# A change to a kernel

A Trainium2 kernel in raw Bass. Each change is traced through the code before it is run; then its result is given, and at the end why.

## The inputs

From the reference program:

~~~python
D_MODEL = 1024
BATCH = 1
SEQ = 512
DEPTH = 1
CTX_LEN = 256
GRID_W = 64
HEAD_DIM = 128
N_Q_HEADS = D_MODEL // HEAD_DIM
N_KV_HEADS = N_Q_HEADS // 4
GQA_GROUP = N_Q_HEADS // N_KV_HEADS
ROPE_AXIS_DIM = HEAD_DIM // 2
ROPE_THETA = 10000.0
Q_BLOCK = 128
CONV_DIM = D_MODEL
CONV_WIDTH = 31
PEER_HEADS = 8
PEER_N_KEYS = 128
PEER_EXPERTS = PEER_N_KEYS * PEER_N_KEYS
PEER_TOPK = 16
PEER_KEY_DIM = 256
PEER_HALF = PEER_KEY_DIM // 2
PEER_CHUNK = 128
N_MOD = 6
EPS = 1e-6
Q_W = N_Q_HEADS * HEAD_DIM
KV_W = N_KV_HEADS * HEAD_DIM
IN_SPLITS = (Q_W, Q_W + KV_W, Q_W + 2 * KV_W, Q_W + 2 * KV_W + 2 * CONV_DIM, Q_W + 2 * KV_W + 2 * CONV_DIM + D_MODEL)
IN_W = IN_SPLITS[-1] + D_MODEL
N_MIXERS = 4
HEAD_DIM_2 = 64
N_Q_HEADS_2 = D_MODEL // HEAD_DIM_2
N_KV_HEADS_2 = 4
GQA_GROUP_2 = N_Q_HEADS_2 // N_KV_HEADS_2
ATTN_Q_DIM = N_Q_HEADS_2 * HEAD_DIM_2
ATTN_KV_DIM = N_KV_HEADS_2 * HEAD_DIM_2
ATTN_IN_DIM = ATTN_Q_DIM + 2 * ATTN_KV_DIM
SWA_WINDOW = 128
def setup_inputs(seed=0):
    out = dict(first_inputs(seed))
    for name, value in second_inputs(seed + 1).items():
        if name != "x":
            out[name + "_2"] = value
    return out
def setup_inputs(seed=0):
    import zlib
    import numpy as np
    out = dict(_drawn_inputs(seed))
    spreads = {}
    factors = {'ctx': 4.949,
     'b_mod': 3.969,
     'norm1_g': 2.966,
     'q_norm_g': 8.0,
     'k_norm_g': 8.0,
     'conv_b': 8.0,
     'conv_ln_g': 3.062,
     'conv_ln_b': 8.0,
     'norm_mix_2': 5.83,
     'norm_ffn_2': 4.054,
     'swa_sinks_2': 30.808}
    for name, (base, spread) in spreads.items():
        noise = np.random.default_rng([zlib.crc32(name.encode()), seed]).standard_normal(out[name].shape)
        drawn = base * np.exp(spread * noise) if base else spread * noise
        out[name] = __import__('jax').numpy.asarray(drawn.astype(out[name].dtype))
    for name, factor in factors.items():
        out[name] = (out[name] * factor).astype(out[name].dtype)
    return out
~~~

## The kernel

This version passes the check below. Parts that the changes do not touch are left out, as marked.

~~~python
from contextlib import ExitStack
import concourse.bass as bass
from concourse import mybir
F32 = mybir.dt.float32
F32R = mybir.dt.float32r
BF16 = mybir.dt.bfloat16
U32 = mybir.dt.uint32
ACT = mybir.ActivationFunctionType
ALU = mybir.AluOpType
AX = mybir.AxisListType
P = 128
D = 1024
KT = D // P
T = 512
TT = T // P
# ... lines 16 to 24 left out
TOPK = 16
NK = 128
NH2, HD2 = 16, 64
FF = 2816
FT = FF // P
# ... lines 30 to 34 left out
MOD_RING = RAW_SLOTS
U = MOD1
KV = U + 2 * KT
# ... lines 38 to 42 left out
WQ = WO + KT
EU = WQ + HP
EV = EU + NK
SW = EV + NK
SO = SW + 12
GU = SO + KT
DN = GU + 2 * FT
PANELS = DN + FT
TOPS_AT = (17, 29, 41, 54, 68, 83, 98, 114)
# ... lines 52 to 58 stand in the diff
ND = DT * P
PICKS = PH * TOPK
VS = 8
AHEAD = 28
PACE_AT = 22
LAG = 3
SMALL = {}
_at = 0
for _name, _n in (("b_mod", MOD_N), ("norm1", KT), ("norm2", KT), ("final1", KT), ("conv_w", KT * TAPS),
                  ("conv_b", KT), ("ln_g", KT), ("ln_b", KT), ("q_g", 1), ("k_g", 1), ("mix", KT), ("ffn", KT),
                  ("final2", KT), ("c", 2 * KT), ("sinks", NH2), ("slopes", NH2), ("ident", P), ("ones", P),
# ... lines 70 to 103 left out
A_TK = A_IJ + 64 * TOPK
# ... lines 105 to 117 left out
A_DIST = A_V2 + TT * 2 * P
A_S2 = A_DIST + 2 * 256
# ... lines 120 to 124 left out
def build(nc, panels, mod2_d, small, xT_d, ctxT_d, rope_d, keys_d, dist_d, w_d, ge_d, out):
    with ExitStack() as ctx:
# ... lines 127 to 131 left out
        raw = sb("raw", [P, RAW, D])
        whi = sb("whi", [P, SPLIT, D], F32R)
        wlo = sb("wlo", [P, SPLIT, D], F32R)
        a_hi = sb("a_hi", [P, KT, T], F32R)
        a_lo = sb("a_lo", [P, KT, T], F32R)
        b_hi = sb("b_hi", [P, KT, T], F32R)
        b_lo = sb("b_lo", [P, KT, T], F32R)
# ... lines 139 to 148 left out
        rstd = sb("rstd", [P, T])
        nt = sb("nt", [P, 2, T])
        ar = sb("ar", [P, ARENA])
        ps = ctx.enter_context(nc.psum_tensor("ps", [P, 8, T], F32))
        def area(at, *dims):
            n = 1
            for d in dims:
                n *= d
            v = ar[:, at:at + n]
            if len(dims) == 2:
                v = v.rearrange("p (a b) -> p a b", a=dims[0])
            elif len(dims) == 3:
                v = v.rearrange("p (a b c) -> p a b c", a=dims[0], b=dims[1])
            return v
        def col(name, i=0, n=1):
            at = SMALL[name][0] + i
            return sm[:, at:at + n]
        ident, ones, perm = col("ident", 0, P), col("ones", 0, P), col("perm", 0, P)
# ... lines 167 to 169 left out
        landed = [sem(f"landed{i}") for i in range(RAW)]
        hi_ready = sem("hi_ready")
        lo_ready = sem("lo_ready")
        used = sem("used")
        bank_done = sem("bank_done")
        bank_free = sem("bank_free")
# ... lines 176 to 180 left out
        sq_ready, sq_used, rt_ready, rstd_ready, nt_ready, nhi_ready, h_ready = sems(
# ... lines 182 to 203 left out
        z_ready, zhi_ready, zlo_ready, y_done, y1_ready, fold_g, fold_s = sems("z_ready zhi_ready zlo_ready y_done y1_ready fold_g fold_s")
        v2_feat, v2_turned, v2_done = sems("v2_feat v2_turned v2_done")
        sc2, bias_ready, bias2, mx2, nmx2, e2, snk2, den2, rec2, pn2, pt2, ptc2, pv2, ohi2, o2 = sems(
# ... lines 207 to 234 left out
        keys = area(A_KEYS, HP, P)
        q_key = area(A_QK, 2, T)
        offs, vals = area(A_OFF, T).bitcast(U32), area(A_VAL, T)
        ge_slot = area(A_GE, 4, T)
        v_rows = area(A_VROW, VS, D)
        w_pick, g_pick = area(A_CW, PICKS), area(A_CW + PICKS, PICKS)
        y_rows = nt[:, :, :].rearrange("p a t -> p (a t)")
        picks_made = []
        w_ring, ge_ring, z = area(A_WR, 4, T), area(A_GR, 4, T), area(A_Z, 2, T)
        q2 = area(A_Q2, 8, T)
        k2 = area(A_K2, 2, T)
        v2 = area(A_V2, TT, 2 * P)
        v2_feat_sb = area(A_S2, 2, T)
        dist = area(A_DIST, 2, 256)
        s2 = area(A_S2, 6, 1024)
        bias = area(A_BIAS, NH2, 256)
        p2T = area(A_PT2, 6, 512)
        hid = area(A_FF, FT, T)
        rstd1 = area(A_R1, T)
# ... lines 254 to 259 stand in the diff
            return g - U if g < EV else g - U - NK
        ROUNDS = 1 + (MOD_RING - MOD1) // RAW
        block = ctx.enter_context(nc.Block())
        @block.sync
        def _(sp):
            sp.dma_start(sm[:, :], small).then_inc(small_in, 16)
            def load(g, u):
                sp.dma_start(raw[:, u, :], panels[g]).then_inc(landed[u], 16)
            def load_dyn(i, g0, u):
                sp.wait_ge(lo_ready, i * 4 + (g0 + u - RAW + 1 - U))
                send(i, g0, u)
            def send(i, g0, u):
                sp.dma_start(raw[:, (g0 + u) % RAW, :],
                             panels[bass.ds(i * 4 + (g0 + u), 1)].rearrange("a p n -> (a p) n")).then_inc(landed[(g0 + u) % RAW], 16)
            sp.dma_start(x[:, :, :], xT_d).then_inc(x_in, 16)
            for u in range(RAW):
                load(u, u)
            def load_mod(h):
                at = slice(MOD_RING + h * RAW, MOD_RING + (h + 1) * RAW)
                sp.dma_start(mod_panels[:, h * RAW:(h + 1) * RAW, :], panels[at].rearrange("a p n -> p a n")).then_inc(mod_in[h], 16)
            load_mod(1)
            load_mod(0)
            for u in range(RAW):
                if u == 2:
                    load_mod(2)
                sp.wait_ge(used, u + 1)
                load(U + u, u)
            sp.dma_start(x_ctx, ctxT_d).then_inc(ctx_in, 16)
# ... lines 288 to 292 left out
            sp.wait_ge(h_ready, 2 * KT)
            sp.dma_start(area(A_COS, 2, T), rope_d).then_inc(rope_in, 16)
# ... lines 295 to 297 left out
            sp.wait_ge(zeros_ready, 1)
            for n in range(ZEROS):
                rows_ = slice(n * NK // ZEROS, (n + 1) * NK // ZEROS)
                sp.dma_start(w_d[rows_, :, 0:ND].rearrange("i j t -> j i t"),
                             rstd[:, 0:ND].unsqueeze(1).to_broadcast([P, NK // ZEROS, ND])).then_inc(zero_out, 16)
# ... lines 303 to 305 left out
            def load_mod2(n, slot):
                sp.dma_start(mod2_ring[:, slot, :], mod2_d[bass.ds(n, 1)].rearrange("a p n -> (a p) n")).then_inc(mod2_in[slot], 16)
            sp.wait_ge(o_ready, NH + 2)
            for n in range(RAW):
                load_mod2(n, n)
            def next_mod2(pair):
                sp.wait_ge(folds2, (pair - 1) * KT)
# ... lines 313 to 324 left out
            sp.wait_ge(h_ready, 3 * KT)
            sp.dma_start(keys, keys_d).then_inc(keys_in, 16)
# ... lines 327 to 329 left out
            def load_wg(i, u):
                sp.dma_start(w_ring[:, u, 0:ND], w_d[bass.ds(i * 4 + u, 1), :, 0:ND].rearrange("a p n -> (a p) n")).then_inc(wg_in[u], 16)
                sp.dma_start(ge_ring[:, u, 0:ND], ge_d[bass.ds(i * 4 + u, 1), :, 0:ND].rearrange("a p n -> (a p) n")).then_inc(wg_in[u], 16)
            for done in scattered:
                sp.wait_ge(done, 16 * PH * TOPK)
            for u in range(4):
                sp.wait_ge(ge_out[u], 16)
                load_wg(0, u)
            for u in range(4):
                load_dyn(0, EV, u)
            for done in ge_out:
                sp.wait_ge(done, 16 * (NK // 4))
            with sp.Fori(1, NK // 4) as i:
                for u in range(4):
                    load_dyn(i, EV, u)
                    sp.wait_ge(z_ready, i * 4 + (u - 4 + 1))
# ... lines 346 to 352 stand in the diff
                load_dyn(0, PANELS - 2, u)
            for k in range(KT):
                sp.wait_ge(out_done, k + 1)
                sp.dma_start(out[:, k, :], x[:, k, :]).then_inc(out_written, 16)
            sp.wait_ge(out_written, 16 * KT)
        @block.tensor
        def _(pe):
            def panel(g, u, bank, hi, lo, free, ready=None, each=None):
                pe.wait_ge(lo_ready, g + (1 - U))
                pe.wait_ge(bank_free, free)
                for k in range(KT):
                    if ready:
                        pe.wait_ge(ready[0], ready[1] + k + 1)
                    w_h = whi[:, u % SPLIT, k * P:(k + 1) * P]
                    w_l = wlo[:, u % SPLIT, k * P:(k + 1) * P]
                    pe.matmul(bank, w_h, hi[:, k, :], start=(k == 0), stop=False)
                    pe.matmul(bank, w_h, lo[:, k, :], start=False, stop=False)
                    last = pe.matmul(bank, w_l, hi[:, k, :], start=False, stop=(k == KT - 1))
                    if k == KT - 1:
                        last.then_inc(used, 1)
                    if each:
                        each(k)
            def two_panels(g, hi, lo, free, ready):
                def tile(u, k):
                    if k == 0:
                        pe.wait_ge(lo_ready, g + u + (1 - U))
                        pe.wait_ge(bank_free, free + u)
# ... lines 380 to 386 left out
                    if k == KT - 1:
                        last.then_inc(used, 1)
# ... lines 389 to 393 left out
            def strips(first, count, hi, lo, after=None, ready=None, banks=(0, 1, 2, 3), two=False, each=None):
                def four(i, ready=None, each=None):
                    for u in range(4):
                        if not (ready and two and u < 2):
                            panel(i * 4 + (first + u), u, ps[:, banks[u], :], hi, lo, i * 4 + (r_of(first) + u + 1), ready if u == 0 else None,
                                  each if u == 0 else None)
                        elif u == 0:
                            two_panels(first, hi, lo, r_of(first) + 1, ready)
                        if after:
                            after(i, u)
                    if after:
                        after(i, 4)
                four(0, ready, each)
                if count > 4:
                    with pe.Fori(1, count // 4) as i:
                        four(i)
# ... lines 410 to 416 left out
            def norm_total(n, acc, bank=4):
                pe.wait_ge(sq_used, n * KT + KT - 1)
                pe.matmul(ps[:, bank, :], ones, acc, start=True, stop=False)
                pe.wait_ge(sq_ready, n * KT + KT)
                pe.matmul(ps[:, bank, :], ones, sq[:, (KT - 1) % 2, :], start=False, stop=True).then_inc(sq_used, 1)
# ... lines 422 to 427 left out
            def rows_of(g):
# ... lines 429 to 433 left out
                last.then_inc(used, RAW)
            def turn_rows(g):
                at, bank = 2 * (g % 2), g // 2 * RAW
                for j in range(RAW):
                    rows_ = slice(32 * j, 32 * j + 2)
# ... lines 439 to 582 left out
            with pe.Fori(0, 2 * KT // 4) as i:
                for u in range(4):
                    hi, lo = (a_hi, a_lo) if u % 2 == 0 else (b_hi, b_lo)
# ... lines 586 to 634 left out
            def rows(g, u, n, split, hi, lo, free=None, last=False, cols=T, rest=None, slot=None):
                pe.wait_ge(lo_ready, g + (1 - U))
                pe.wait_ge(split, n + 1)
                at = u if slot is None else slot
                first = free is not None
                for d in (4, 5, 6, 7, 0, 1, 2, 3) if first else range(KT):
                    if first and d < 4:
                        pe.wait_ge(bank_free, free + d + 1)
# ... lines 643 to 646 left out
                    end = pe.matmul(ps[:, d, 0:cols], w_l, hi[:, at, 0:cols], start=False, stop=last)
                    if rest:
                        end = rest(d)
                    if d == (3 if first else KT - 1):
                        end.then_inc(used, 1)
                    elif last:
                        end.then_inc(bank_done, 1)
            def sparse_rows(d):
                if d == 0:
                    pe.wait_ge(v_added, PICKS)
                return pe.transpose(ps[:, d, ND:T], y_rows[:, d * P:(d + 1) * P], ident)
            for u in range(4):
                rows(EV + u, u, u, zlo_ready, a_hi, a_lo, None if u else r_of(EU) + NK, cols=ND)
            with pe.Fori(1, NK // 4 - 1) as i:
                for u in range(4):
                    rows(i * 4 + (EV + u), u, i * 4 + u, zlo_ready, a_hi, a_lo, cols=ND)
            for u in range(4):
                n = NK - 4 + u
# ... lines 665 to 680 stand in the diff
                b, kt, half = groups[2 * m]
                if m:
                    pe.wait_ge(bias2, 8 * m)
                for r in range(4):
                    for half in range(2):
                        rows_ = slice(half * HD2, (half + 1) * HD2)
                        dst = ps[:, 4 + 2 * half + r // 2, (r % 2) * 256 + (P if b == 0 else 0):(r % 2) * 256 + 256]
                        last = pe.matmul(dst, q2[rows_, kt * 4 + r, b * P:(b + 1) * P],
                                         k2[rows_, kt, max(b - 1, 0) * P:(b + 1) * P], start=True, stop=True)
                last.then_inc(sc2, 1)
            def swa_turn(n):
                b, kt, half = groups[n]
                tiles = (1,) if b == 0 else (0, 1)
                pe.wait_ge(pn2, n + 1)
                if n:
                    pe.wait_ge(ptc2, n)
                for s in tiles:
                    for r in range(4):
                        last = pe.transpose(ps[:, s, r * P:(r + 1) * P], s2[:, n % 6, r * 256 + s * P:r * 256 + (s + 1) * P], ident)
                last.then_inc(pt2, 1)
            def swa_values(m):
# ... lines 702 to 716 stand in the diff
            def out_half(u, half):
                if half == 0:
                    pe.wait_ge(lo_ready, SO + u + (1 - U))
                    pe.wait_ge(bank_free, r_of(SO) + u + 1)
                    pe.wait_ge(bias2, 4 * len(groups))
                    pe.wait_ge(o2, TT)
                else:
                    pe.wait_ge(o2, 2 * TT)
                for k in range(4 * half, 4 * half + 4):
# ... lines 726 to 769 stand in the diff
            for k in range(2, KT):
                panel(SO + k, k % 4, ps[:, 4 + k % 4, :], b_hi, b_lo, r_of(SO) + k + 1)
            def last_stat(i, u):
                if isinstance(i, int) and u == 0:
                    norm_total(5, rstd[:, :])
            strips(GU, 2 * FT, a_hi, a_lo, last_stat, (h_ready, 4 * KT))
            for u in range(4):
                rows(DN + u, u, u, dlo_ready, b_hi, b_lo, None if u else r_of(DN))
            with pe.Fori(1, FT // 4) as i:
                for u in range(4):
                    rows(i * 4 + (DN + u), u, i * 4 + u, dlo_ready, b_hi, b_lo)
            for u in range(FT % 4):
                n = FT - FT % 4 + u
                rows(DN + n, u, n, dlo_ready, b_hi, b_lo, last=n == FT - 1)
# ... lines 784 to 786 left out
        def _(act):
            def hi(g, u, i=None):
                act.wait_ge(landed[u % RAW], (g // 4 + ROUNDS) * 16 if i is None else i)
                act.wait_ge(used, g - SPLIT + 1)
                act.activation(whi[:, u % SPLIT, :], raw[:, u % RAW, :], ACT.Copy).then_inc(hi_ready, 1)
            def hi_next(i, first, u):
                hi(i * 4 + (first + u + 1), first + u + 1, (i + ((first + u + 1) // 4 + ROUNDS)) * 16)
            def step(i, first, u):
                hi_next(i, first, u)
                act.wait_ge(used, i * 4 + (first + u + 1))
# ... lines 797 to 804 left out
            def norm_root(n, rt, bank=4):
                act.wait_ge(sq_used, (n + 1) * KT)
                act.activation(rt, ps[:, bank, :], ACT.Sqrt, bias=EPS, scale=1.0 / D).then_inc(rt_ready, 1)
            def norm_sq(n, src, width=T, rt=rstd[:, :], tiles=range(KT), made=None):
# ... lines 809 to 813 left out
                act.activation(rt, ps[:, 4, 0:width], ACT.Sqrt, bias=EPS, scale=1.0 / D).then_inc(rt_ready, 1)
            def norm_hi_tile(n, k, dst, shift):
                act.wait_ge(nt_ready, n * KT + k + 1)
                act.activation(dst[:, k, :], nt[:, k % 2, :], ACT.Identity, bias=shift(k)).then_inc(nhi_ready, 1)
# ... lines 818 to 823 left out
            def row_copy(g):
                act.wait_ge(used, RAW * (g + 1))
                for j in range(RAW):
                    rows_ = slice(32 * j, 32 * j + 2)
                    act.activation(mod_rows[rows_, g, :], ps[rows_, 5 + g % 2, 0:P], ACT.Copy).then_inc(row_ready, 1)
# ... lines 829 to 834 left out
            def first_hi(u):
                act.wait_ge(landed[u], (U // 4 + ROUNDS) * 16)
                act.activation(whi[:, u, :], raw[:, u, :], ACT.Copy).then_inc(hi_ready, 1)
# ... lines 838 to 849 left out
            act.wait_ge(used, U + 1)
            hi_next(0, U, 1)
            act.wait_ge(used, U + 2)
            act.activation(sq[:, 0, :], ps[:, 1, :], ACT.Sigmoid).then_inc(gate_ready, 1)
            act.wait_ge(sq_used, 2 * KT)
            act.activation(rstd_c, ps[:, 4, 0:CTX], ACT.Sqrt, bias=EPS, scale=1.0 / D).then_inc(rt_ready, 1)
# ... lines 856 to 1015 left out
            def key_queries(n):
# ... lines 1017 to 1019 left out
                act.wait_ge(used, WQ + n + 1)
                act.activation(q_key[:, u % 2, :], ps[:, u, :], ACT.Copy).then_inc(bank_free, 1)
                act.wait_ge(bank_free, 4 + r_of(WQ) + n + 1)
                act.sem_inc(qk_ready, 1)
            def gelu(i, u, between=None):
# ... lines 1025 to 1027 left out
                act.wait_ge(used, i * 4 + (EU + u + 1))
                if not isinstance(i, int) or i:
                    act.wait_ge(ge_out[u], i * 16)
                act.activation(ge_slot[:, u, :], ps[:, u, :], ACT.Gelu).then_inc(bank_free, 1)
                act.wait_ge(bank_free, i * 4 + (4 + r_of(EU) + u + 1))
                act.dma_start(ge_d[bass.ds(i * 4 + u, 1)].rearrange("a p n -> (a p) n"), ge_slot[:, u, :]).then_inc(ge_out[u], 16)
            def soft_exp(h):
                act.wait_ge(soft_d, h + 1)
                rows_ = best[:, h * TT:(h + 1) * TT, :]
                act.activation(rows_, rows_, ACT.Exp).then_inc(soft_e, 1)
# ... lines 1038 to 1051 left out
            def z_hi(i, u):
                n = i * 4 + u
                act.wait_ge(z_ready, n + 1)
                if not isinstance(n, int) or n >= 4:
                    act.wait_ge(used, n + (EV - 4 + 1))
                act.activation(a_hi[:, z_slot(n) if isinstance(n, int) else u % 4, 0:ND], z[:, u % 2, 0:ND], ACT.Copy).then_inc(zhi_ready, 1)
# ... lines 1058 to 1077 left out
            for k in range(KT):
                act.wait_ge(y_done, k + 1)
                act.wait_ge(used, SW if k == KT - 1 else SW - 1)
                act.activation(a_hi[:, k, :], x[:, k, :], ACT.Copy, scale=gain3[:, k:k + 1]).then_inc(nhi_ready, 1)
# ... lines 1082 to 1084 left out
            hi_next(0, SW, 0)
            act.wait_ge(sq_used, 4 * KT)
            act.activation(rstd[:, :], ps[:, 1, :], ACT.Sqrt, bias=EPS * EPS, scale=1.0 / D).then_inc(rt_ready, 1)
            for u in range(1, 4):
                hi_next(0, SW, u)
            for k in range(KT):
                sum_sq_tile(4, k, rstd1)
            hi_next(0, SW + 4, 0)
            norm_root(4, rstd1, 6)
            act.wait_ge(dist_in, 16)
# ... lines 1095 to 1100 stand in the diff
                act.wait_ge(nmx2, 2 * (n + 1))
                at = P if groups[n][0] == 0 else 0
                for r in range(4):
                    act.activation(s2[:, n % 6, r * 256 + at:(r + 1) * 256], s2[:, n % 6, r * 256 + at:(r + 1) * 256], ACT.Exp,
                                   bias=tiny[:, o + 4 + r:o + 5 + r], accum_out=tiny[:, o + 8 + r:o + 9 + r]).then_inc(e2, 1)
                act.activation(tiny[:, o + 12:o + 16], tiny[:, o + 12:o + 16], ACT.Exp).then_inc(snk2, 1)
            def swa_out(n):
                act.wait_ge(pt2, n + 1)
                if n >= 3:
                    act.wait_ge(pv2, (n - 3) // 2 + 1)
                first = 1 if groups[n][0] == 0 else 0
                to = 2 * (n % 3)
                act.activation(p2T[:, to + first:to + 2, :], ps[:, first:2, :], ACT.Copy).then_inc(ptc2, 1)
            def swa_hi(m):
# ... lines 1115 to 1153 stand in the diff
                act.activation(a_hi[:, k, :], x[:, k, :], ACT.Copy, scale=col("ffn", k)).then_inc(nhi_ready, 1)
                sum_sq_tile(5, k, rstd[:, :])
            for k in range(KT):
                if k:
                    hi_next(k // 4, SO, k % 4)
                    wide_hi(k - 1)
            wide_hi(KT - 1)
            def gate_up(i, first=False):
                for u in range(4):
                    hi_next(i, GU, u)
                    if first and u == 0:
                        norm_root(5, rstd[:, :])
                    if u % 2 == 0:
# ... lines 1167 to 1169 left out
                        act.activation(sq[:, u // 2, :], nt[:, u // 2, :], ACT.Silu).then_inc(gate_ready, 1)
# ... lines 1171 to 1173 left out
            def hid_hi(i, u):
                n = i * 4 + u
                if not isinstance(n, int) or n >= 4:
                    act.wait_ge(used, n + (DN - 4 + 1))
                act.activation(b_hi[:, u % 4, :], hid[:, bass.ds(n, 1), :] if not isinstance(n, int) else hid[:, n, :],
                               ACT.Copy).then_inc(dhi_ready, 1)
# ... lines 1180 to 1196 left out
        def _(dve):
            def lo(g, u):
                dve.wait_ge(hi_ready, g + (1 - U))
                dve.tensor_tensor(wlo[:, u % SPLIT, :], raw[:, u % RAW, :], f32(whi[:, u % SPLIT, :]), ALU.subtract).then_inc(lo_ready, 1)
            def lo_next(i, first, u):
                lo(i * 4 + (first + u + 1), u + 1)
            def done(i, first, u):
                dve.wait_ge(used, i * 4 + (first + u + 1))
            def step(i, first, u):
                lo_next(i, first, u)
                dve.wait_ge(used, i * 4 + (first + u + 1))
            def norm_rstd(n, r=rstd[:, :]):
                dve.wait_ge(rt_ready, n + 1)
                dve.reciprocal(r, r).then_inc(rstd_ready, 1)
                dve.wait_ge(rstd_ready, n + 1)
            def norm_apply(m, src, gain, shift, hi_, lo_, width=T, r=rstd[:, :], middle=None):
                def low(k):
                    dve.wait_ge(nhi_ready, m * KT + k + 1)
                    dve.scalar_tensor_tensor(lo_[:, k, 0:width], nt[:, k % 2, 0:width], shift(k), f32(hi_[:, k, 0:width]),
                                             ALU.add, ALU.subtract).then_inc(h_ready, 1)
                for k in range(KT):
                    if middle and k == KT // 2:
                        middle()
                    if k >= 2:
                        low(k - 2)
                        dve.wait_ge(h_ready, m * KT + k - 1)
                    elif m:
                        dve.wait_ge(h_ready, m * KT)
# ... lines 1225 to 1233 left out
            def fold(chains_, sem_, base, ks=range(KT)):
                count = len(chains_)
                for k in ks:
                    for c, (dst, src, cond) in enumerate(chains_):
# ... lines 1238 to 1240 left out
                        else:
                            dve.wait_ge(sem_, base + ((k - 1) * count + c + 1))
# ... lines 1243 to 1247 left out
            def add_bias(half, sem_):
                at = slice(half * KT // 2, (half + 1) * KT // 2)
# ... lines 1250 to 1458 left out
            def fold_half(q, half):
# ... lines 1460 to 1464 left out
                at, ring = q % 2 * 4 + 2 * half, 2 * half
# ... lines 1466 to 1586 left out
            C = TT
# ... lines 1588 to 1593 left out
            more = area(A_TK + 2 * C * 256, TOPK)
# ... lines 1595 to 1597 left out
            def axis_tops(h, c):
                rows_ = range((2 * h + c) * TT, (2 * h + c + 1) * TT)
# ... lines 1600 to 1602 left out
            def pair_tops(h):
                rows_ = range(h * TT, (h + 1) * TT)
# ... lines 1605 to 1634 left out
            def token_picks(h):
# ... lines 1636 to 1666 left out
                for t in range(DT):
# ... lines 1668 to 1677 left out
                    dve.tensor_tensor(vals[:, a_], w[:, t, :], more, ALU.add).then_inc(pick_ready, 1)
# ... lines 1679 to 1707 left out
            dve.tensor_tensor(gain3[:, :], col("final1", 0, KT), col("mix", 0, KT), ALU.mult).then_inc(fold_g, 1)
            dve.tensor_tensor(root3[:, :], col("final1", 0, KT), col("final1", 0, KT), ALU.mult).then_inc(fold_g, 1)
# ... lines 1710 to 1715 left out
            def z_lo(n):
                dve.wait_ge(zhi_ready, n + 1)
                dve.tensor_tensor(a_lo[:, z_slot(n), 0:ND], z[:, n % 2, 0:ND], f32(a_hi[:, z_slot(n), 0:ND]), ALU.subtract).then_inc(zlo_ready, 1)
# ... lines 1719 to 1746 left out
            def await_bank(k, layer, first_of_next):
                if k < KT - 1:
                    dve.wait_ge(bank_done, layer * (KT - 1) + k + 1)
                else:
                    dve.wait_ge(used, first_of_next)
            def scaled_lo(m, k, gain):
                dve.wait_ge(nhi_ready, m * KT + k + 1)
                dve.scalar_tensor_tensor(a_lo[:, k, :], x[:, k, :], gain, f32(a_hi[:, k, :]), ALU.mult, ALU.subtract).then_inc(h_ready, 1)
            for k in range(KT):
                await_bank(k, 0, SW)
                dve.scalar_tensor_tensor(x[:, k, :], ps[:, k, :], mod[:, 5 * KT + k, 0:1], x[:, k, :], ALU.mult, ALU.add).then_inc(y_done, 1)
# ... lines 1758 to 1784 stand in the diff
                o = 16 * (n % 6)
                dve.wait_ge(sc2, n // 2 + 1)
                if n >= 6:
                    dve.wait_ge(pt2, n - 5)
                for r in range(4):
                    h = 8 * kt + 4 * half + r
                    at = P if b == 0 else 0
                    dve.tensor_tensor_reduce(s2[:, n % 6, r * 256 + at:(r + 1) * 256],
                                             ps[:, 4 + 2 * half + r // 2, (r % 2) * 256 + at:(r % 2) * 256 + 256],
                                             bias[:, h, at:256], 1.0, -3.0e38, ALU.add, ALU.max, tiny[:, o + r:o + r + 1]).then_inc(bias2, 1)
                dve.wait_ge(bias2, 4 * (n + 1))
                h = 8 * kt + 4 * half
                dve.scalar_tensor_tensor(tiny[:, o + 4:o + 8], tiny[:, o:o + 4], -1.0, less_sinks[:, h:h + 4], ALU.mult, ALU.min).then_inc(nmx2, 1)
                dve.wait_ge(nmx2, 2 * n + 1)
                dve.tensor_tensor(tiny[:, o + 12:o + 16], col("sinks", h, 4), tiny[:, o + 4:o + 8], ALU.add).then_inc(nmx2, 1)
            def swa_norm(n):
# ... lines 1801 to 1803 left out
                dve.tensor_tensor(tiny[:, o + 8:o + 12], tiny[:, o + 8:o + 12], tiny[:, o + 12:o + 16], ALU.add).then_inc(den2, 1)
                dve.wait_ge(den2, n + 1)
                dve.reciprocal(tiny[:, o + 12:o + 16], tiny[:, o + 8:o + 12]).then_inc(rec2, 1)
                dve.wait_ge(rec2, n + 1)
                at = P if groups[n][0] == 0 else 0
                pr = s2[:, n % 6, :].rearrange("p (r n) -> p r n", r=4)[:, :, at:256]
                dve.tensor_tensor(pr, pr, tiny[:, o + 12:o + 16].unsqueeze(2).to_broadcast([P, 4, 256 - at]), ALU.mult).then_inc(pn2, 1)
            def swa_lo(m):
# ... lines 1812 to 1852 stand in the diff
            pair_bias(7)
            lo_next(0, SO, 0)
            swa_lo(4)
            pair_norm(6)
            swa_lo(5)
            pair_norm(7)
            swa_lo(6)
            swa_lo(7)
            dve.wait_ge(y1_ready, KT)
            for k in range(KT):
                if k:
                    lo_next(k // 4, SO, k % 4)
                dve.wait_ge(used, SO + k + 1)
                dve.tensor_tensor(x[:, k, :], ps[:, 4 + k % 4, :], x[:, k, :], ALU.add).then_inc(x_ready, 1)
                dve.wait_ge(x_ready, KT + k + 1)
                dve.sem_inc(bank_free, 1)
# ... lines 1869 to 1873 left out
            def gate_up(i, first=False):
                for u in range(4):
# ... lines 1876 to 1879 left out
                    dve.wait_ge(used, i * 4 + (GU + u + 1))
                    if u % 2 == 0:
                        if not first:
                            dve.wait_ge(gate_ready, p + (2 * KT - 1))
                        dve.tensor_tensor(nt[:, u // 2, :], ps[:, u, :], rstd[:, :], ALU.mult).then_inc(gs_ready, 1)
                        dve.wait_ge(gs_ready, p + 1)
                        dve.sem_inc(bank_free, 1)
                    else:
                        at = slice(p, p + 1) if isinstance(p, int) else bass.ds(p, 1)
                        dve.tensor_tensor(hid[:, at, :], ps[:, u, :], rstd[:, :], ALU.mult).then_inc(up_ready, 1)
                        dve.wait_ge(up_ready, p + 1)
                        dve.sem_inc(bank_free, 1)
                        dve.wait_ge(gate_ready, p + (2 * KT + 1))
                        dve.tensor_tensor(hid[:, at, :], hid[:, at, :], sq[:, u // 2, :], ALU.mult).then_inc(act_done, 1)
# ... lines 1894 to 1914 left out
            for k in range(KT):
                await_bank(k, 1, PANELS)
# ... lines 1917 to 1919 left out
            for k in range(KT):
                dve.scalar_tensor_tensor(x[:, k, :], x[:, k, :], col("final2", k), rstd[:, :], ALU.mult, ALU.mult).then_inc(out_done, 1)
        @block.gpsimd
        def _(pool):
# ... lines 1924 to 1927 left out
            def column(s):
                h, k = s // TOPK, s % TOPK
                at = (h * TT + DT) * TOPK + k
# ... lines 1931 to 1971 left out
def kernel(**inputs):
# ... lines 1973 to 1997 left out
    panels = np.concatenate([
# ... lines 1999 to 2010 left out
        first = d % half < quarter
# ... lines 2012 to 2019 left out
        "final1": tiles(a["final_norm_g"]), "conv_w": a["conv_dw"][0].T.reshape(KT, P, TAPS).transpose(1, 0, 2).reshape(P, -1),
# ... lines 2021 to 2041 left out
~~~

## The check

Each version is built for the chip and then run in the instruction-level simulator with its race detector on. The run must end, and the outputs must be finite and agree with the reference within bounds. A version can fail by a data race, a semaphore race, a deadlock, NaN or inf, wrong values, a read of memory that it has not written, or a refusal by the build. The simulator fills memory that was never written with NaN and refuses most reads of bytes that still belong to an earlier tile.

## Change 1, to the kernel above

~~~diff
--- before.py
+++ after.py
@@ -52,7 +52,8 @@
 RAW = RAW_SLOTS
 SPLIT = 2
 BANKS = 4
-SWB = (0, 2, 3, 1)
+SWB = (0, 2, 3, 1, 0, 2, 3, 3, 3, 3, 3, 3)
+SW_ORDER = (0, 2, 4, 5, 6, 7, 1, 3, 8, 9, 10, 11)
 ZEROS = 32
 ATT = NH * TT
 DT = TT - 1
@@ -254,6 +255,8 @@
         gain3, root3 = gs1, gs1c
         def mod2_bank(n):
             return 7 if n < KT or n >= MOD2A else 6
+        def values_bank(m):
+            return 2 if m < 3 else 2 + m % 2
         def z_slot(n):
             return KT - 1 if n == NK - 1 else n % 4
         def r_of(g):
@@ -346,7 +349,10 @@
                     load_wg(i, u)
             sp.wait_ge(z_ready, NK)
             sp.dma_start(area(A_DIST, 2, 256), dist_d).then_inc(dist_in, 16)
-            with sp.Fori(0, (PANELS - SW) // 4) as i:
+            for n, w in enumerate(SW_ORDER):
+                sp.wait_ge(lo_ready, SW + n - RAW + 1 - U)
+                sp.dma_start(raw[:, (SW + n) % RAW, :], panels[SW + w]).then_inc(landed[(SW + n) % RAW], 16)
+            with sp.Fori(3, (PANELS - SW) // 4) as i:
                 for u in range(4):
                     load_dyn(i, SW, u)
             for u in range((PANELS - SW) % 4):
@@ -665,16 +671,14 @@
                 last = n == NK - 1
                 rows(EV + n, u, n, zlo_ready, a_hi, a_lo, last=last, cols=ND, rest=sparse_rows if last else None, slot=z_slot(n))
             pe.wait_ge(y_done, 2)
-            for u in range(4):
-                first = u == 0
-                panel(SW + u, u, ps[:, SWB[u], :], a_hi, a_lo, r_of(SW) + u + 1, (h_ready, 3 * KT) if first else None,
+            def swa_panel(p):
+                first = p == 0
+                panel(SW + p, p % 4, ps[:, SWB[p], :], a_hi, a_lo, r_of(SW) + (p + 1 if p < 7 else p + 4), (h_ready, 3 * KT) if first else None,
                       (lambda k: norm_stat(3, k, bank=1)) if first else None)
-                if u == 2:
-                    pe.wait_ge(rt_ready, 4)
-            for u in range(2):
+            def turn_v(u, bank):
                 pe.wait_ge(v2_feat, u + 1)
                 for s in range(TT):
-                    last = pe.transpose(ps[:, 4 + u, s * P:(s + 1) * P], v2_feat_sb[:, u, s * P:(s + 1) * P], ident)
+                    last = pe.transpose(ps[:, bank, s * P:(s + 1) * P], v2_feat_sb[:, u, s * P:(s + 1) * P], ident)
                 last.then_inc(v2_turned, 1)
             groups = [(b, kt, half) for kt in range(2) for b in reversed(range(TT)) for half in range(2)]
             def swa_scores(m):
@@ -702,15 +706,19 @@
                 b, kt, half = groups[2 * m]
                 tiles = (1,) if b == 0 else (0, 1)
                 pe.wait_ge(ptc2, 2 * m + 2)
-                if m == 1:
-                    pe.wait_ge(bank_free, r_of(SW + 4) + 12)
-                if m >= 2:
+                if m == 0:
+                    pe.wait_ge(v2_done, 2)
+                elif m < 3:
+                    pe.wait_ge(o2, m)
+                else:
                     pe.wait_ge(o2, m - 1)
+                if m == 3:
+                    pe.wait_ge(bank_free, r_of(SW) + 16)
                 for s in tiles:
                     for half in range(2):
                         rows_ = slice(half * HD2, (half + 1) * HD2)
                         kv = 2 * kt + half
-                        last = pe.matmul(ps[rows_, 2 + m % 2, :], v2[:, b - 1 + s, kv * HD2:(kv + 1) * HD2],
+                        last = pe.matmul(ps[rows_, values_bank(m), :], v2[:, b - 1 + s, kv * HD2:(kv + 1) * HD2],
                                          p2T[:, 2 * ((2 * m + half) % 3) + s, :],
                                          start=(s == tiles[0]), stop=(s == 1))
                 last.then_inc(pv2, 1)
@@ -726,44 +734,59 @@
                     last = split3(ps[:, 4 + u, :], u, k, b_hi[:, k, :], b_lo[:, k, :], k == 0, k == KT - 1)
                 if half:
                     last.then_inc(used, 1)
-            def query_sums(i, u):
-                if i == u == 0:
-                    norm_total(4, rstd1, bank=6)
-            strips(SW + 4, 4, a_hi, a_lo, query_sums, banks=SWB)
-            panel(SW + 8, 0, ps[:, 3, :], a_hi, a_lo, r_of(SW + 4) + 7)
-            pe.wait_ge(v2_done, 2)
+            swa_panel(0)
+            swa_panel(1)
+            swa_panel(2)
+            turn_v(0, 4)
+            pe.wait_ge(rt_ready, 4)
+            swa_panel(3)
+            swa_panel(4)
+            norm_total(4, rstd1, bank=6)
+            swa_panel(5)
+            swa_panel(6)
+            pe.wait_ge(v2_done, 1)
             pe.wait_ge(rt_ready, 5)
-            pe.wait_ge(bank_free, r_of(SW + 4) + 8)
+            pe.wait_ge(bank_free, r_of(SW) + 10)
             swa_scores(0)
-            panel(SW + 9, 1, ps[:, 3, :], a_hi, a_lo, r_of(SW + 4) + 9)
+            swa_panel(7)
             swa_scores(1)
+            swa_panel(8)
             swa_turn(0)
-            panel(SW + 10, 2, ps[:, 3, :], a_hi, a_lo, r_of(SW + 4) + 10)
+            turn_v(1, 2)
+            swa_scores(2)
             swa_turn(1)
-            swa_scores(2)
+            swa_panel(9)
+            swa_values(0)
             swa_turn(2)
-            panel(SW + 11, 3, ps[:, 3, :], a_hi, a_lo, r_of(SW + 4) + 11)
+            swa_scores(3)
             swa_turn(3)
-            swa_scores(3)
-            swa_values(0)
+            swa_panel(10)
             swa_turn(4)
             swa_values(1)
             swa_turn(5)
+            swa_panel(11)
+            swa_turn(6)
+            pe.wait_ge(bank_free, r_of(SW) + 16)
             swa_scores(4)
-            swa_turn(6)
             swa_values(2)
             swa_turn(7)
             swa_scores(5)
-            for m in (4, 5):
-                swa_scores(m + 2)
-                swa_turn(2 * m)
-                swa_values(m - 1)
-                swa_turn(2 * m + 1)
-            for m in (6, 7):
-                swa_turn(2 * m)
-                swa_values(m - 1)
-                out_half(m - 6, 0)
-                swa_turn(2 * m + 1)
+            swa_values(3)
+            swa_turn(8)
+            swa_scores(6)
+            swa_turn(9)
+            swa_scores(7)
+            swa_turn(10)
+            swa_values(4)
+            swa_turn(11)
+            swa_turn(12)
+            swa_values(5)
+            out_half(0, 0)
+            swa_turn(13)
+            swa_turn(14)
+            swa_values(6)
+            out_half(1, 0)
+            swa_turn(15)
             swa_values(7)
             out_half(0, 1)
             out_half(1, 1)
@@ -1095,6 +1118,8 @@
             def bias_tiles(n):
                 for h in range(2 * n, 2 * n + 2):
                     act.activation(bias[:, h, :], dist[:, 0, :], ACT.Copy, scale=col("slopes", h)).then_inc(bias_ready, 1)
+            def swa_panel_hi(p):
+                hi_next((p - 5) // 4, SW + 4, (p - 5) % 4)
             groups = [(b, kt, half) for kt in range(2) for b in reversed(range(TT)) for half in range(2)]
             def swa_exp(n):
                 o = 16 * (n % 6)
@@ -1115,39 +1140,57 @@
                 b, kt, half = groups[2 * m]
                 act.wait_ge(pv2, m + 1)
                 act.activation(b_hi[:, kt * 4:kt * 4 + 4, b * P:(b + 1) * P],
-                               ps[:, 2 + m % 2, :].rearrange("p (r t) -> p r t", r=4), ACT.Copy).then_inc(ohi2, 1)
-            for n in range(1, 5):
-                bias_tiles(n - 1)
-                hi_next(n // 4, SW + 4, n % 4)
-            hi_next(1, SW + 4, 1)
+                               ps[:, values_bank(m), :].rearrange("p (r t) -> p r t", r=4), ACT.Copy).then_inc(ohi2, 1)
+            for n in range(4):
+                bias_tiles(n)
+                swa_panel_hi(6 + n)
+            bias_tiles(4)
             swa_exp(0)
             swa_exp(1)
-            bias_tiles(4)
-            hi_next(1, SW + 4, 2)
-            swa_out(0)
+            swa_panel_hi(10)
             swa_exp(2)
             swa_exp(3)
+            swa_out(0)
+            swa_panel_hi(11)
             swa_out(1)
-            bias_tiles(5)
-            hi_next(1, SW + 4, 3)
-            swa_out(2)
             swa_exp(4)
             swa_exp(5)
+            swa_hi(0)
+            swa_out(2)
+            swa_panel_hi(12)
             swa_out(3)
-            swa_hi(0)
+            swa_exp(6)
+            swa_exp(7)
+            bias_tiles(5)
+            swa_out(4)
+            swa_hi(1)
+            swa_out(5)
             bias_tiles(6)
             bias_tiles(7)
-            for m in range(2, 8):
-                more = 2 * m + 2 < len(groups)
-                swa_out(2 * m)
-                if more:
-                    swa_exp(2 * m + 2)
-                swa_hi(m - 1)
-                swa_out(2 * m + 1)
-                if more:
-                    swa_exp(2 * m + 3)
-                if m == 5:
-                    hi_next(0, SO, 0)
+            swa_out(6)
+            swa_hi(2)
+            swa_out(7)
+            swa_exp(8)
+            swa_hi(3)
+            swa_exp(9)
+            swa_out(8)
+            swa_exp(10)
+            swa_out(9)
+            swa_exp(11)
+            swa_out(10)
+            swa_exp(12)
+            swa_hi(4)
+            hi_next(0, SO, 0)
+            swa_out(11)
+            swa_exp(13)
+            swa_exp(14)
+            swa_out(12)
+            swa_hi(5)
+            swa_exp(15)
+            swa_out(13)
+            swa_out(14)
+            swa_hi(6)
+            swa_out(15)
             swa_hi(7)
             def wide_hi(k):
                 act.wait_ge(x_ready, KT + k + 1)
@@ -1758,27 +1801,38 @@
                 if k:
                     scaled_lo(3, k - 1, gain3[:, k - 1:k])
             scaled_lo(3, KT - 1, gain3[:, KT - 1:KT])
-            lo_next(0, SW, 0)
+            def swa_panel_lo(p):
+                lo(SW + p, p % 4)
+            def key2(kt, p):
+                dve.wait_ge(used, SW + p + 1)
+                dve.tensor_tensor(k2[:, kt, :], ps[:, SWB[p], :], rstd[:, :], ALU.mult).then_inc(bank_free, 1)
+            def value2(u, p):
+                dve.wait_ge(used, SW + p + 1)
+                dve.tensor_tensor(v2_feat_sb[:, u, :], ps[:, SWB[p], :], rstd[:, :], ALU.mult).then_inc(v2_feat, 1)
+                dve.wait_ge(v2_feat, u + 1)
+                dve.sem_inc(bank_free, 1)
+            def value2_out(u, bank):
+                dve.wait_ge(v2_turned, u + 1)
+                dve.tensor_copy(v2[:, :, u * P:(u + 1) * P], ps[:, bank, :].rearrange("p (s n) -> p s n", n=P)).then_inc(v2_done, 1)
+            def query2(n, p):
+                dve.wait_ge(used, SW + p + 1)
+                dve.scalar_tensor_tensor(q2[:, n, :], ps[:, SWB[p], :], HD2 ** -0.5, rstd[:, :], ALU.mult, ALU.mult).then_inc(bank_free, 1)
+            def residual(first, count):
+                for n in range(first, first + count):
+                    dve.scalar_tensor_tensor(x[:, n, :], x[:, n, :], col("final1", n), rstd1, ALU.mult, ALU.mult).then_inc(y1_ready, 1)
+            swa_panel_lo(1)
             norm_rstd(3)
-            for u in range(1, 4):
-                lo_next(0, SW, u)
-                if u == 1:
-                    dve.wait_ge(used, SW + 1)
-                    dve.tensor_tensor(k2[:, 0, :], ps[:, SWB[0], :], rstd[:, :], ALU.mult).then_inc(bank_free, 1)
-                if u == 2:
-                    dve.wait_ge(used, SW + 2)
-                    dve.tensor_tensor(k2[:, 1, :], ps[:, SWB[1], :], rstd[:, :], ALU.mult).then_inc(bank_free, 1)
-            for u in range(2):
-                dve.wait_ge(used, SW + u + 3)
-                dve.tensor_tensor(v2_feat_sb[:, u, :], ps[:, SWB[2 + u], :], rstd[:, :], ALU.mult).then_inc(v2_feat, 1)
-            dve.wait_ge(v2_feat, 2)
-            dve.sem_inc(bank_free, 2)
+            swa_panel_lo(2)
+            key2(0, 0)
+            swa_panel_lo(3)
+            value2(0, 1)
+            swa_panel_lo(4)
             for k in range(1, KT - 1):
                 add_sq(4, k, rstd1)
-            lo_next(1, SW, 0)
-            for u in range(2):
-                dve.wait_ge(v2_turned, u + 1)
-                dve.tensor_copy(v2[:, :, u * P:(u + 1) * P], ps[:, 4 + u, :].rearrange("p (s n) -> p s n", n=P)).then_inc(v2_done, 1)
+            query2(0, 2)
+            value2_out(0, 4)
+            swa_panel_lo(5)
+            query2(1, 3)
             groups = [(b, kt, half) for kt in range(2) for b in reversed(range(TT)) for half in range(2)]
             def swa_bias(n):
                 b, kt, half = groups[n]
@@ -1812,41 +1866,51 @@
                 b, kt, half = groups[2 * m]
                 dve.wait_ge(ohi2, m + 1)
                 at = slice(b * P, (b + 1) * P)
-                dve.tensor_tensor(b_lo[:, kt * 4:kt * 4 + 4, at], ps[:, 2 + m % 2, :].rearrange("p (r t) -> p r t", r=4),
+                dve.tensor_tensor(b_lo[:, kt * 4:kt * 4 + 4, at], ps[:, values_bank(m), :].rearrange("p (r t) -> p r t", r=4),
                                   f32(b_hi[:, kt * 4:kt * 4 + 4, at]), ALU.subtract).then_inc(o2, 1)
-            def query(n):
-                dve.wait_ge(used, SW + 4 + n + 1)
-                dve.scalar_tensor_tensor(q2[:, n, :], ps[:, SWB[n] if n < 4 else 3, :], HD2 ** -0.5, rstd[:, :], ALU.mult, ALU.mult).then_inc(bank_free, 1)
-                if n == 0:
-                    norm_rstd(4, rstd1)
-                dve.scalar_tensor_tensor(x[:, n, :], x[:, n, :], col("final1", n), rstd1, ALU.mult, ALU.mult).then_inc(y1_ready, 1)
             def pair_bias(m):
                 swa_bias(2 * m)
                 swa_bias(2 * m + 1)
             def pair_norm(m):
                 swa_norm(2 * m)
                 swa_norm(2 * m + 1)
-            query(0)
+            query2(2, 4)
             dve.tensor_scalar(less_sinks[:, :], col("sinks", 0, NH2), -1.0, None, ALU.mult).then_inc(mx2, 1)
-            for n in range(1, 5):
-                lo_next(0, SW + 4, n)
-                query(n)
+            swa_panel_lo(6)
+            norm_rstd(4, rstd1)
+            query2(3, 5)
+            swa_panel_lo(7)
+            residual(0, 4)
+            key2(1, 6)
+            swa_panel_lo(8)
             dve.wait_ge(mx2, 1)
             dve.wait_ge(bias_ready, NH2 // 2)
             pair_bias(0)
-            for n in range(5, 8):
-                lo_next(0, SW + 4, n)
-                pair_norm(n - 5)
-                query(n)
-                pair_bias(n - 4)
+            value2(1, 7)
+            swa_panel_lo(9)
+            pair_bias(1)
+            pair_norm(0)
+            query2(4, 8)
+            swa_panel_lo(10)
+            value2_out(1, 2)
+            pair_bias(2)
+            pair_norm(1)
+            query2(5, 9)
+            swa_panel_lo(11)
+            pair_bias(3)
             swa_lo(0)
+            pair_norm(2)
+            query2(6, 10)
+            swa_panel_lo(12)
             pair_norm(3)
+            swa_lo(1)
+            residual(4, 4)
+            query2(7, 11)
             dve.wait_ge(bias_ready, NH2)
             pair_bias(4)
-            swa_lo(1)
+            swa_lo(2)
             pair_bias(5)
             pair_norm(4)
-            swa_lo(2)
             pair_bias(6)
             swa_lo(3)
             pair_norm(5)
~~~

### Trace

1. The diff, in order.
 - Constants: `SWB` grows to 12 banks, and `SW_ORDER` permutes the twelve SW panels.
 - Helpers: `values_bank(m)` gives 2 for m<3, else 2 + m%2.
 - sync: twelve static loads into `raw`, then `Fori` from 3.
 - PE: `swa_panel` with new `bank_free` counts; `turn_v` takes a bank; `swa_values` gets new waits; scores, turns, values and panels are reordered.
 - ACT: `swa_panel_hi`, and a reordered exp/out/hi schedule.
 - DVE: `key2`, `value2`, `value2_out`, `query2` and `residual` replace the loops, interleaved with `pair_bias`, `pair_norm` and `swa_lo`.

2. Loads. Positions 0..11 take panels 0,2,4,5,6,7,1,3,8,9,10,11. Old order: 0,1 keys; 2,3 values; 4..11 queries. Consumers are `key2(0,0)`, `value2(0,1)`, `query2(0,2)`, `query2(1,3)`, `query2(2,4)`, `query2(3,5)`, `key2(1,6)`, `value2(1,7)`, then queries 4..7 at 8..11. Position 6 holds panel 1 (key 1) and position 7 holds panel 3 (value 1). All match. `Fori(3, ...)` resumes at SW+12, so no panel is skipped. Each load keeps the wait `lo_ready >= SW+n-RAW+1-U`.

3. `bank_free`. Let R = r_of(SW) = EV-U. The last gelu leaves 4 + r_of(EU) + NK = R+4. DVE increments follow in this order: positions 0,1,2,...,11 give R+5,...,R+16. Is each bank drained before reuse?
 - p=4 (bank 0) waits R+5, position 0 read. p=5 (bank 2) waits R+6, position 1 read. p=6 (bank 3) waits R+7, position 2 read.
 - p=7 waits R+11, position 6 read. p=8 waits R+12, p=11 waits R+15, position 10 read.
 - The total stays twelve, and `out_half` waits r_of(SO)+u+1 = R+13+u, which is below R+16.
 The counts agree.

4. Banks for transposes. `turn_v(0, 4)` writes bank 4, and `swa_scores(0)` waits `v2_done >= 1` before rewriting it. `norm_total(4, ..., bank=6)` is read by ACT's root, and scores wait `rt_ready >= 5`. `swa_turn(0)` writes banks 0 and 1. Those held positions 4 and 3, drained at R+9 and R+8, and R+10 was awaited before `swa_scores(0)`. `turn_v(1, 2)` writes bank 2, whose position 5 was drained at R+10. `swa_values(0)` then waits `v2_done >= 2`. No bank conflict is found here.

5. Can the front part stall?
 - `swa_panel_hi(p)` gives g = SW+4+(p-5)+1 = SW+p, right for p=6..12. hi(SW+5) needs `used >= SW+4`, met after position 3.
 - `norm_total(4)` sits after position 4. The squares come from `sum_sq_tile` on ACT before hi(SW+5), and `add_sq` on DVE follows only lo(4). No circle.
 - DVE `norm_rstd(4, rstd1)` follows lo(6). ACT's hi(6) comes after `norm_root(4, rstd1, 6)`, so the root is ahead.
 - `pair_bias(0)` wants `bias_ready >= 8`. ACT's tiles 0..3 give 8, the last before hi(9). hi(9) needs `used >= SW+8`, after position 7, whose operands lo(7) and R+11 are issued on DVE before `pair_bias(0)`.
 The machine therefore reaches `pair_bias(0)` and position 7.

6. Which bytes does `v2_feat_sb` occupy? `v2_feat_sb = area(A_S2, 2, T)` spans A_S2 .. A_S2+1023, with u=1 at columns 512..1023. `s2 = area(A_S2, 6, 1024)` puts slot 0 at A_S2 .. A_S2+1023. The two are the same bytes. In the old order both feature tiles were turned by PE before `swa_scores(0)`, so the score scratch came only afterwards.

7. Who touches slot 0 in the new DVE order? It reads `pair_bias(0)`, `value2(1, 7)`, `swa_panel_lo(9)`, `pair_bias(1)`, `pair_norm(0)`. groups[0] is (3, 0, 0), so `at` = 0. `swa_bias(0)` writes `s2[:, 0, r*256:(r+1)*256]` for r=0..3, columns 0..1023. Next, `value2(1, 7)` writes `v2_feat_sb[:, 1, :]`, columns 512..1023 of that slot. The scores of heads r=2 and r=3 are overwritten by V features before `swa_norm(0)` could finish with them.

8. Is ACT ordered against that write? `swa_exp(0)` waits `nmx2 >= 2*(n+1)` = 2, and both increments come from `swa_bias(0)`. It reads and writes s2 slot 0 in place for r=0..3. Before it, ACT issued hi(SW+9), which needs `used >= SW+8`. `value2(1, 7)` starts on the same `used >= SW+8`. Nothing in `swa_exp(0)` waits `v2_feat >= 2` or R+12, and `value2` waits for no `e2` increment. The r=2 and r=3 Exp accesses and the DVE write of columns 512..1023 are unordered. The Trainium skill's architecture overview says engines are independent and synchronize only through semaphores, so this is a hazard between DVE and ACT.

9. A second overlap: `turn_v(1, 2)` on PE waits `v2_feat >= 2`, then reads `v2_feat_sb[:, 1, s*P:(s+1)*P]`, the same columns. `swa_exp(0)` may be writing them. ACT's exp waits on neither `v2_turned` nor `v2_done`. That pair is unordered too, and `swa_norm(0)` on DVE also rewrites the slot without waiting for `v2_turned`, since `value2_out(1, 2)` stands after `pair_norm(0)`. A wait on `e2` does not cover PE's read.

10. Is any other alias relevant? Slot 0 was safe for `value2(0, 1)`: it writes columns 0..511, PE turns them before scores, and DVE's `value2_out(0, 4)` waits `v2_turned >= 1` before `pair_bias(0)`. Only the second feature tile is late.

11. `values_bank`: m=0,1,2 share bank 2. m=1 waits `o2 >= 1` and m=2 waits `o2 >= 2`, so each is drained first. m=3 takes bank 3 after R+16. m=4 takes bank 2 after `o2 >= 3`. These close.

12. Weighing. Counts, banks and panel order hold, and no stall appears before position 7. The shared bytes of `v2_feat_sb[:, 1, :]` and `s2[:, 0, 512:1024]` give unordered accesses by DVE, ACT and PE on every schedule. Wrong values would follow as well, since the scores are clobbered, but the race detector should report the unordered accesses first. The forecast is a data race.

Verdict before the run: it fails with a data race (chance of passing: 4 in 100).

### Result

The version failed with a data race.

~~~text
RaceCondition: Single-core race (core 0)
READ(ar) without proper synchronization with prior op WRITE(ar) which is DVE instruction #2429, but this READ is only synchronized with DVE instructions through #2418.
Prior Instruction I-12792 : DVE TensorTensor wait:S[used]>=364 out=[dt.float32@ar_set+7168:[[20736, 128], [1, 512]]] in=[dt.float32@ps_set+1536:[[4096, 128], [1, 512]], dt.float32@rstd_set:[[512, 128], [1, 512]]] op=AluOpType.mult  update:S[v2_feat]++1
Current Instruction I-7507 : ACT Activation out=[dt.float32@ar_set+7168:[[20736, 128], [1, 256]], dt.float32@tiny_set+10:[[96, 128], [1, 1]]] in=[dt.float32@ar_set+7168:[[20736, 128], [1, 256]], dt.float32@tiny_set+6:[[96, 128], [1, 1]], 1, 0] func=ActivationFunctionType.Exp  update:S[e2]++1
~~~

## Trying a fix

Steps 6 to 8 found this: ACT's Exp at `ar` offset 7168, head r=2 of `s2` slot 0, meets `value2(1, 7)`'s unordered `v2_feat` write. Tile 1 needs bytes idle until PE turns it; slot 5 is idle until `pair_bias(2)`, which also cures step 9.

~~~diff
--- before.py
+++ after.py
@@ -246,5 +246,5 @@
         k2 = area(A_K2, 2, T)
         v2 = area(A_V2, TT, 2 * P)
-        v2_feat_sb = area(A_S2, 2, T)
+        v2_feat_sb = area(A_S2, 6, 2 * T)
         dist = area(A_DIST, 2, 256)
         s2 = area(A_S2, 6, 1024)
@@ -679,5 +679,5 @@
                 pe.wait_ge(v2_feat, u + 1)
                 for s in range(TT):
-                    last = pe.transpose(ps[:, bank, s * P:(s + 1) * P], v2_feat_sb[:, u, s * P:(s + 1) * P], ident)
+                    last = pe.transpose(ps[:, bank, s * P:(s + 1) * P], v2_feat_sb[:, 5 * u, s * P:(s + 1) * P], ident)
                 last.then_inc(v2_turned, 1)
             groups = [(b, kt, half) for kt in range(2) for b in reversed(range(TT)) for half in range(2)]
@@ -1809,5 +1809,5 @@
             def value2(u, p):
                 dve.wait_ge(used, SW + p + 1)
-                dve.tensor_tensor(v2_feat_sb[:, u, :], ps[:, SWB[p], :], rstd[:, :], ALU.mult).then_inc(v2_feat, 1)
+                dve.tensor_tensor(v2_feat_sb[:, 5 * u, 0:T], ps[:, SWB[p], :], rstd[:, :], ALU.mult).then_inc(v2_feat, 1)
                 dve.wait_ge(v2_feat, u + 1)
                 dve.sem_inc(bank_free, 1)
~~~

Feature tile 1 moves to columns 0..511 of slot 5. Its first score write is `swa_bias(5)`, after `value2_out(1, 2)` has waited `v2_turned >= 2`. No count, wait or arena size changes. Tile 0 stays put. The new risk is an earlier tenant of slot 5's bytes in left-out lines, likely finished by `used >= SW + 8`. A walk through the later scores, turns and values meets no circular wait, so a pass is expected. Chance of passing: 88 in 100.

The patched version passed the check.

The run confirms that a separate place for the second feature tile ends the race; the patched version was not run on a chip. The patch cures the fault, adds no wait and keeps the new order. It gives up nothing visible. One phrase is false: "which also cures step 9". `turn_v(1, 2)` follows `swa_turn(0)`, which waits `pn2 >= 1`, so PE had no second race there, only overwritten data to read.

## Why change 1 failed

The deciding rule comes from the code: two names placed at `A_S2` share bytes, so every write through one must be ordered with the accesses to the same bytes through the other, on all engines.

The passing kernel wrote both feature tiles, and PE turned both, before `swa_scores(0)`. The bias additions into slot 0 waited on `sc2`, which protected these lines.

The Trainium skill's architecture overview calls unsynced concurrent access a real hazard. On a chip, heads r=2 and r=3 would also lose their scores or probabilities to V features in either order (not run).

The trace in hindsight. The forecast was right, by the real cause. Steps 6 to 8 decided it: shared bytes, DVE order, and `swa_exp(0)` waiting only for `nmx2 >= 2`. Step 9 is false, and so is step 12 where it counts PE among the unordered engines. Step 9 overlooks that PE runs `swa_turn(0)` before `turn_v(1, 2)`, and that the last write of `swa_norm(0)` gives the `pn2` count which `swa_turn(0)` awaits. PE's read is therefore ordered after that rewrite, and also after `swa_exp(0)`: `swa_norm(0)` must wait for it in its left-out first lines, since the patched version passed and no printed wait orders the two. The message names only the DVE write and the ACT read. Recounted: position n frees its bank at R+5+n, so `p=7` waits R+11 after position 6 and `p=11` waits R+15 after position 10. In the patched version DVE writes the second feature tile to slot 5 and PE reads it there, so neither touches slot 0 for it. The patched version leaves the counts and banks of steps 3, 4 and 11 unaltered.

To carry over. When a change delays the production of one of two tiles past the first use of a scratch area, compute the column ranges of every name whose bytes overlap that area. Check on all engines that each delayed write is ordered with the accesses to the same bytes through the other names, that its reads are ordered with their writes, and that neither name's values are overwritten before their last use.
